# A change to a kernel

A Trainium2 kernel in Tile. Each change is traced through the code before it is run; then its result is given, and at the end why.

## The reference

~~~python
import math
import jax, jax.numpy as jnp
from jax import lax
import numpy as np
D_MODEL = 1024
BATCH = 1
SEQ = 2048
DEPTH = 1
D_MIX = D_MODEL
D_POOL = D_MIX // 2
D_SSM = D_MIX - D_POOL
POOL_WINDOWS = (2, 4, 8, 16)
N_POOL_GROUPS = len(POOL_WINDOWS)
POOL_GROUP = D_POOL // N_POOL_GROUPS
SSM_GROUP = 16
N_SSM_GROUPS = D_SSM // SSM_GROUP
SSM_STATE = 64
D_FF = -(-8 * D_MODEL // (3 * 256)) * 256
RMS_EPS = 1e-6
DT_MIN = 1e-3
DT_MAX = 1e-1
kernel_name = "hybrid_pool_s5_parallel_heads"
def rmsnorm(x, g):
    xf = x.astype(jnp.float32)
    y = xf * lax.rsqrt(jnp.mean(xf * xf, axis=-1, keepdims=True) + RMS_EPS)
    return y.astype(x.dtype) * g
def pool_mixer(u, w_pool, scale):
    b, l, _ = u.shape
    ug = u.astype(jnp.float32).reshape(b, l, N_POOL_GROUPS, POOL_GROUP)
    cs = jnp.cumsum(ug, axis=1)
    n_pos = jnp.arange(1, l + 1, dtype=jnp.float32)
    diffs = []
    for gi, w in enumerate(POOL_WINDOWS):
        c = cs[:, :, gi]
        lagged = jnp.pad(c, ((0, 0), (w, 0), (0, 0)))[:, :l]
        mean = (c - lagged) / jnp.minimum(n_pos, float(w))[None, :, None]
        diffs.append(mean - ug[:, :, gi])
    d = jnp.stack(diffs, axis=2)
    y = jnp.einsum('blgc,gcd->blgd', d, w_pool.astype(jnp.float32)).reshape(b, l, D_POOL)
    return (y * scale.astype(jnp.float32)).astype(u.dtype)
def _complex_affine_combine(e1, e2):
    a1r, a1i, b1r, b1i = e1
    a2r, a2i, b2r, b2i = e2
    ar = a2r * a1r - a2i * a1i
    ai = a2r * a1i + a2i * a1r
    br = a2r * b1r - a2i * b1i + b2r
    bi = a2r * b1i + a2i * b1r + b2i
    return ar, ai, br, bi
def ssm_mixer(u, lam_re, lam_im, log_dt, b_re, b_im, c_re, c_im, d_skip, w_glu, b_glu):
    f32 = jnp.float32
    bsz, l, _ = u.shape
    ug = u.astype(f32).reshape(bsz, l, N_SSM_GROUPS, SSM_GROUP)
    lr, li = lam_re.astype(f32), lam_im.astype(f32)
    dt = jnp.exp(log_dt.astype(f32))[:, None]
    mag = jnp.exp(lr * dt)
    abar_r = mag * jnp.cos(li * dt)
    abar_i = mag * jnp.sin(li * dt)
    den = lr * lr + li * li
    nr, ni = abar_r - 1.0, abar_i
    coef_r = (nr * lr + ni * li) / den
    coef_i = (ni * lr - nr * li) / den
    br, bi = b_re.astype(f32), b_im.astype(f32)
    bbar_r = coef_r[..., None] * br - coef_i[..., None] * bi
    bbar_i = coef_r[..., None] * bi + coef_i[..., None] * br
    bu_r = jnp.einsum('blgh,gph->blgp', ug, bbar_r)
    bu_i = jnp.einsum('blgh,gph->blgp', ug, bbar_i)
    a_r = jnp.broadcast_to(abar_r, (1, l, N_SSM_GROUPS, SSM_STATE))
    a_i = jnp.broadcast_to(abar_i, (1, l, N_SSM_GROUPS, SSM_STATE))
    _, _, s_r, s_i = lax.associative_scan(_complex_affine_combine, (a_r, a_i, bu_r, bu_i), axis=1)
    y = (jnp.einsum('blgp,ghp->blgh', s_r, c_re.astype(f32))
         - jnp.einsum('blgp,ghp->blgh', s_i, c_im.astype(f32))
         + d_skip.astype(f32) * ug).reshape(bsz, l, D_SSM)
    y = jax.nn.gelu(y)
    y = y * jax.nn.sigmoid(y @ w_glu.astype(f32) + b_glu.astype(f32))
    return y.astype(u.dtype)
def swiglu(h, w_gate, w_up, w_down):
    return (jax.nn.silu(h @ w_gate) * (h @ w_up)) @ w_down
def setup_inputs(seed: int = 0) -> dict:
    key = jax.random.key(seed)
    ks = jax.random.split(key, 24)
    f32 = jnp.float32
    nrm = lambda k, s, sc: jax.random.normal(k, s, f32) * sc
    res_scale = (2 * DEPTH) ** -0.5
    n_idx = jnp.arange(SSM_STATE, dtype=f32)
    lam_re = -0.5 + nrm(ks[5], (DEPTH, N_SSM_GROUPS, SSM_STATE), 0.01)
    lam_im = math.pi * n_idx[None, None, :] + nrm(ks[6], (DEPTH, N_SSM_GROUPS, SSM_STATE), 0.01)
    log_dt = jax.random.uniform(ks[7], (DEPTH, N_SSM_GROUPS), f32, math.log(DT_MIN), math.log(DT_MAX))
    return {
        "x": nrm(ks[0], (BATCH, SEQ, D_MODEL), 1.0),
        "norm_mix": 1.0 + nrm(ks[1], (DEPTH, D_MODEL), 0.02),
        "w_in": nrm(ks[2], (DEPTH, D_MODEL, D_MIX), D_MODEL ** -0.5),
        "w_pool": nrm(ks[3], (DEPTH, N_POOL_GROUPS, POOL_GROUP, POOL_GROUP), POOL_GROUP ** -0.5),
        "pool_scale": 1.0 + nrm(ks[4], (DEPTH, D_POOL), 0.02),
        "lam_re": lam_re,
        "lam_im": lam_im,
        "log_dt": log_dt,
        "b_re": nrm(ks[8], (DEPTH, N_SSM_GROUPS, SSM_STATE, SSM_GROUP), (2 * SSM_GROUP) ** -0.5),
        "b_im": nrm(ks[9], (DEPTH, N_SSM_GROUPS, SSM_STATE, SSM_GROUP), (2 * SSM_GROUP) ** -0.5),
        "c_re": nrm(ks[10], (DEPTH, N_SSM_GROUPS, SSM_GROUP, SSM_STATE), (2 * SSM_STATE) ** -0.5),
        "c_im": nrm(ks[11], (DEPTH, N_SSM_GROUPS, SSM_GROUP, SSM_STATE), (2 * SSM_STATE) ** -0.5),
        "d_skip": nrm(ks[12], (DEPTH, N_SSM_GROUPS, SSM_GROUP), 1.0),
        "w_glu": nrm(ks[13], (DEPTH, D_SSM, D_SSM), D_SSM ** -0.5),
        "b_glu": nrm(ks[14], (DEPTH, D_SSM), 0.01),
        "w_out": nrm(ks[15], (DEPTH, D_MIX, D_MODEL), D_MIX ** -0.5 * res_scale),
        "norm_ffn": 1.0 + nrm(ks[16], (DEPTH, D_MODEL), 0.02),
        "w_gate": nrm(ks[17], (DEPTH, D_MODEL, D_FF), D_MODEL ** -0.5),
        "w_up": nrm(ks[18], (DEPTH, D_MODEL, D_FF), D_MODEL ** -0.5),
        "w_down": nrm(ks[19], (DEPTH, D_FF, D_MODEL), D_FF ** -0.5 * res_scale),
        "norm_final": 1.0 + nrm(ks[20], (D_MODEL,), 0.02),
    }
def reference(x, norm_mix, w_in, w_pool, pool_scale, lam_re, lam_im, log_dt, b_re, b_im,
              c_re, c_im, d_skip, w_glu, b_glu, w_out, norm_ffn, w_gate, w_up, w_down,
              norm_final):
    h = x
    for i in range(DEPTH):
        u = rmsnorm(h, norm_mix[i]) @ w_in[i]
        u_pool, u_ssm = u[..., :D_POOL], u[..., D_POOL:]
        y_pool = pool_mixer(u_pool, w_pool[i], pool_scale[i])
        y_ssm = ssm_mixer(u_ssm, lam_re[i], lam_im[i], log_dt[i], b_re[i], b_im[i],
                          c_re[i], c_im[i], d_skip[i], w_glu[i], b_glu[i])
        h = h + jnp.concatenate([y_pool, y_ssm], axis=-1) @ w_out[i]
        h = h + swiglu(rmsnorm(h, norm_ffn[i]), w_gate[i], w_up[i], w_down[i])
    return rmsnorm(h, norm_final)
_drawn_inputs = setup_inputs
def setup_inputs(seed=0):
    import zlib
    import numpy as np
    out = dict(_drawn_inputs(seed))
    spreads = {}
    factors = {'norm_mix': 5.755,
     'pool_scale': 6.846,
     'lam_re': 64.0,
     'lam_im': 43.616,
     'log_dt': 44.56,
     'b_re': 61.28,
     'b_im': 62.256,
     'c_re': 62.248,
     'c_im': 61.488,
     'b_glu': 200.0,
     'norm_ffn': 16.771,
     'norm_final': 25.868}
    for name, (base, spread) in spreads.items():
        noise = np.random.default_rng([zlib.crc32(name.encode()), seed]).standard_normal(out[name].shape)
        drawn = base * np.exp(spread * noise) if base else spread * noise
        out[name] = __import__('jax').numpy.asarray(drawn.astype(out[name].dtype))
    for name, factor in factors.items():
        out[name] = (out[name] * factor).astype(out[name].dtype)
    return out
~~~

## The kernel

This version passes the check below. Parts that the changes do not touch are left out, as marked.

~~~python
import math
from collections import deque
from contextlib import ExitStack
import numpy as np
import concourse.bass as bass
import concourse.tile as tile
from concourse import mybir
from concourse._compat import with_exitstack
from concourse.masks import make_identity
F32 = mybir.dt.float32
F32R = mybir.dt.float32r
I32 = mybir.dt.int32
ALU = mybir.AluOpType
ACTF = mybir.ActivationFunctionType
MUL, ADD, SUB = ALU.mult, ALU.add, ALU.subtract
D = 1024
KD = D // 128
# ... lines 18 to 24 stand in the diff
        self.pool, self.free_ids, self.of = pool, deque(f"{tag}{i}" for i in range(n)), {}
        self.count = 0
    def __call__(self, shape, dt=F32):
# ... lines 28 to 34 left out
    def free(self, *ts):
        for t in ts:
            tag, _ = self.of.pop(id(t))
            self.free_ids.append(tag)
# ... lines 39 to 44 stand in the diff
    def _go(self, e, ap, a, b):
# ... lines 46 to 57 stand in the diff
        self.eng(e).tensor_tensor(out, a, b, op=op)
        self._cost(e, out)
    def ts(self, e, out, a, s0, s1, op0, op1=None):
        if op1 is None:
            self.eng(e).tensor_scalar(out, a, s0, None, op0=op0)
        else:
            self.eng(e).tensor_scalar(out, a, s0, s1, op0=op0, op1=op1)
        self._cost(e, out)
    def stt(self, e, out, a, s, b, op0, op1):
        self.eng(e).scalar_tensor_tensor(out=out, in0=a, scalar=s, in1=b, op0=op0, op1=op1)
        self._cost(e, out)
    def cp(self, e, out, a):
        self.eng(e).tensor_copy(out, a)
        self._cost(e, out)
    def act(self, out, a, func=ACTF.Copy, **kw):
        self.nc.scalar.activation(out=out, in_=a, func=func, **kw)
        self._go("a", out, 0.22, 0.83e-3)
# ... lines 75 to 84 stand in the diff
            s[0] = self.now if r is None else r
        except StopIteration:
            self.sides.remove(s)
    def poll(self):
# ... lines 89 to 94 stand in the diff
        n = 0
        while s in self.sides:
            self.poll()
            self.now += 0.25
            n += 1
            assert n < 4000, "a stream that cannot end"
    def until(self, cond):
        n = 0
        while not cond():
            self.poll()
            self.now += 0.25
            n += 1
            assert n < 4000, "a wait that cannot end"
    def run(self, gen):
# ... lines 109 to 111 left out
def hybrid_kernel(ctx: ExitStack, tc: tile.TileContext, x4, win, wpl, wglu, wout, wg, wu, wd, vecs, pinv,
                  prm, bep, bst, cst, dsk, out4):
    nc = tc.nc
    cpool = ctx.enter_context(tc.tile_pool(name="const", bufs=1))
    spool = ctx.enter_context(tc.tile_pool(name="slots", bufs=1))
    ppool = ctx.enter_context(tc.tile_pool(name="psum", bufs=1, space=bass.MemoryType.PSUM))
    dpool = ctx.enter_context(tc.tile_pool(name="dram", bufs=1, space=bass.MemoryType.DRAM))
    B, S, T = Slots(spool, "b", NB_), Slots(spool, "s", NS_), Slots(spool, "t", NT_)
    PS = Slots(ppool, "p", 8)
    fl = Flow(nc)
    tt, ts, stt, cp, act, mm = fl.tt, fl.ts, fl.stt, fl.cp, fl.act, fl.mm
    def bank():
        return PS([128, 512])
# ... lines 125 to 131 stand in the diff
    nwt = cpool.tile([128, 4, 4], F32, name="nwt")
    sgn = cpool.tile([128, 2], F32, name="sgn")
    psw = cpool.tile([128, 4], F32, name="psw")
    gmix, gffn, gfin = vec[:, 0:8], vec[:, 8:16], vec[:, 16:24]
    pscale, bglu = vec[:, 24:28], vec[:, 28:32]
# ... lines 137 to 140 left out
    def load(dst, src):
        nc.sync.dma_start(dst, src)
    def split(raw, hi, lo, g=None, e="v"):
        if g is None:
            act(hi, raw)
            tt(e, lo, raw, hi.bitcast(F32), SUB)
        else:
            act(hi, raw, scale=g)
            stt(e, lo, raw, g, hi.bitcast(F32), MUL, SUB)
    def sq_add(acc, src, first, e="g"):
        sq = S([128, 2, 512])
        act(sq, src, ACTF.Square)
        if first:
            return sq
        tt(e, acc, acc, sq, ADD)
        S.free(sq)
        return acc
    def rsqrt_cols(acc, idx, e="g"):
        s1 = T([128, 512])
        tt(e, s1, acc[:, 0, :], acc[:, 1, :], ADD)
        S.free(acc)
        yield max(fl.t["a"], fl.t[e]) + 0.5
        ps = bank()
        for j in range(4):
            mm(ps[:, j:j + 1], s1[:, j * 128:(j + 1) * 128], mean, True, True, 0.07)
        T.free(s1)
        a, y, h, hh = (nwt[:, i, :] for i in range(4))
        ts("v", a, ps[:, 0:4], EPS, None, ADD)
        PS.free(ps)
        ts("v", h.bitcast(I32), a.bitcast(I32), 1, None, ALU.logical_shift_right)
        ts("v", y.bitcast(I32), h.bitcast(I32), -1.0, float(0x5F3759DF), MUL, ADD)
        for i in range(3):
            tt("v", h, y, y, MUL)
            tt("v", h, h, a, MUL)
            ts("v", h, h, -0.5, 1.5, MUL, ADD)
            tt("v", rstd[:, idx, :] if i == 2 else y, y, h, MUL)
        yield fl.t["v"] + 1.5
    def rbank(idx):
        diag = T([128, 4, 128])
        for j in range(4):
            ts("v", diag[:, j, :], ident, rstd[:, idx, j:j + 1], None, MUL)
        yield fl.t["v"] + 0.3
        ps = bank()
        for j in range(4):
            mm(ps[:, j * 128:(j + 1) * 128], ones, diag[:, j, :], True, True, 0.22)
# ... lines 186 to 218 stand in the diff
        PS.free(ps)
        Rt[tb] = r
    def a_unit(key, tb, m, ps, last, after_q=None):
        hi, lo = whl[m]
        for q in range(4):
            xh, xl = xhl[key, tb, q]
            for i in range(2):
                k = 2 * q + i
                mm(ps, hi[:, k, :], xh[:, i, :], k == 0, False)
                mm(ps, hi[:, k, :], xl[:, i, :], False, False)
                mm(ps, lo[:, k, :], xh[:, i, :], False, k == 7)
            if last:
                S.free(*xhl.pop((key, tb, q)))
# ... lines 232 to 258 stand in the diff
        cur, prev = u, None
        for l in range(gi + 1):
            s = 1 << l
            yield from room(1, 3)
            nxt = S([128, 8, 128])
            hl = halo[:, gi, l, :]
            if s < 8:
                tt("g", nxt[:, s:8, :], cur[:, s:8, :], cur[:, 0:8 - s, :], ADD)
                tt("g", nxt[:, 0:s, 1:128], cur[:, 0:s, 1:128], cur[:, 8 - s:8, 0:127], ADD)
                tt("g", nxt[:, 0:s, 0], cur[:, 0:s, 0], hl[:, 8 - s:8], ADD)
            else:
                tt("g", nxt[:, :, 1:128], cur[:, :, 1:128], cur[:, :, 0:127], ADD)
                tt("g", nxt[:, :, 0], cur[:, :, 0], hl, ADD)
            if half == 0:
                cp("g", hl, cur[:, :, 127])
            if prev is not None:
                S.free(prev)
            cur = prev = nxt
            yield fl.t["g"] - 2.0
        if half == 0:
            tt("g", cur[:, :, 0:2], cur[:, :, 0:2], pin[:, gi], MUL)
        act(u, u, scale=float(w))
        tt("g", cur, cur, u, SUB)
# ... lines 282 to 306 stand in the diff
    def reduce_angle(a, n1):
        c1 = 6.28125
# ... lines 309 to 336 stand in the diff
        load(W[:, 0:3, :], prm)
        load(raw[:, 0:2], bep)
        bs = S([128, 2, 32, 16])
        load(bs, bst)
        cs_ = S([128, 2, 32, 16])
# ... lines 342 to 412 stand in the diff
        b_r, b_i = raw[:, 0], raw[:, 1]
        tt("g", raw[:, 2], cib, b_i, MUL)
        tt("g", bb[:, 0], crb, b_r, MUL)
        tt("g", bb[:, 0], bb[:, 0], raw[:, 2], SUB)
        tt("g", raw[:, 2], cib, b_r, MUL)
        tt("g", bb[:, 1], crb, b_i, MUL)
        tt("g", bb[:, 1], bb[:, 1], raw[:, 2], ADD)
# ... lines 420 to 435 stand in the diff
    def room(n, keep):
        while S.left() < n + keep:
            yield fl.now + 0.5
    def banks(n):
        while PS.left() < n + 2:
            yield fl.now + 0.5
    mats, tabs, made = {}, {}, set()
    def ssm_table(s, e, keep):
        yield from room(2, keep)
# ... lines 445 to 447 left out
        asn, acs = ss["asn"], ss["acs"]
        fs, fc = wide(asn[:, 0, q, :], 2, sh), wide(acs[:, 0, q, :], 2, sh)
# ... lines 450 to 462 left out
    def ssm_build(b, e, keep):
        yield from room(3, keep)
        pw, bb, bs, cs_ = ss["pw"], ss["bb"], ss["bs"], ss["cs"]
        Q = slice(4 * b, 4 * b + 4)
# ... lines 467 to 471 left out
        br, bi = wide(bb[:, 0, Q, :], 2, sh), wide(bb[:, 1, Q, :], 2, sh)
# ... lines 473 to 507 left out
        for h in range(2):
            ps = bank()
            for i in range(4):
                gg = 8 * b + 4 * h + i
                mm(ps[0:16, i * 128:i * 128 + 16], bs[:, 0, gg, :], cs_[:, 0, gg, :], True, True, 0.07)
                mm(ps[0:16, i * 128 + 16:(i + 1) * 128], bs[:, 0, gg, :],
# ... lines 514 to 516 left out
            tt("v", X[:, 4 * h:4 * h + 4, 0:16], pv[:, :, 0:16], ss["dd"][:, 8 * b + 4 * h:8 * b + 4 * h + 4, :], ADD)
# ... lines 518 to 520 left out
        for j in range(8):
            r = 7 - j
            load(T0[r * 16:(r + 1) * 16, :, 16 * j:128], X[:, :, 0:128 - 16 * j])
        S.free(X)
        mats[b] = (GT, CA, T0)
        yield fl.now + 3
    Ut = {}
    def ssm_load_u(b):
        while B.left() < 1:
            yield fl.now + 1.0
        U = B([128, 8, 256])
        v = us[b].rearrange("(g h) j a c -> j h g (a c)", h=16)
        for j in range(8):
            r = 7 - j
            load(U[r * 16:(r + 1) * 16], v[j])
        Ut[b] = U
        yield fl.now + 5
    def ssm_in(s):
        b, half = divmod(s, 2)
        while b not in mats or b not in Ut:
            yield fl.now + 0.5
        GT, U = mats[b][0], Ut[b]
        yield from banks(2)
        pr, pi = bank(), bank()
        for q in range(2):
            for ri, ps in ((0, pr), (1, pi)):
                for e in range(2):
                    mm(ps[64 * e:64 * e + 64, q * 256:(q + 1) * 256],
                       GT[:, 2 * half + q, ri, 64 * e:64 * e + 64], U[:, 4 * half + 2 * q + e, :], True, True, 0.22)
        vin[s] = (pr, pi)
        if half:
            S.free(GT)
    def ssm_out(s, st):
        b, half = divmod(s, 2)
        CA, T0 = mats[b][1:]
        U = Ut[b]
        for h in range(2):
            yield from banks(1)
            ps = bank()
            for i in range(2):
                g = 2 * h + i
                o = ps[:, i * 256:(i + 1) * 256]
                mm(o, T0[:, 4 * half + g, :], U[:, 4 * half + g, :], True, False, 0.44)
                mm(o, CA[:, 4 * half + g].rearrange("p l h -> p (l h)"), st[:, g, :], False, True, 0.44)
            act(U[:, 4 * half + 2 * h:4 * half + 2 * h + 2, :], ps.rearrange("p (g c) -> p g c", g=2),
                ACTF.Gelu_apprx_tanh)
            PS.free(ps)
            yield
        S.free(st)
        made.add(s)
        if half:
            mats.pop(b)
            S.free(CA, T0)
    vin = {}
    def ssm_lane(keep):
        for s in range(8):
            if s == 0:
                yield from ssm_in(0)
            while s not in tabs or s not in vin:
                yield fl.now + 0.5
            yield from room(3, keep)
            w, tmp, st = S([128, 2, 512]), S([128, 2, 512]), S([128, 4, 256])
            tab, rho = tabs[s], ss["rho"]
            pr, pi = vin.pop(s)
            c, sn = (tab[:, i].rearrange("p q c -> p (q c)") for i in range(2))
            tt("v", w[:, 0], pr, c, MUL)
            tt("v", tmp[:, 0], pi, sn, MUL)
            tt("v", w[:, 1], pi, c, MUL)
            tt("v", tmp[:, 1], pr, sn, MUL)
            PS.free(pr, pi)
            tt("v", w[:, 0], w[:, 0], tmp[:, 0], ADD)
# ... lines 592 to 607 stand in the diff
                tt("v", tmp[:, 1], w[:, 1 - i], sn, MUL)
# ... lines 609 to 617 stand in the diff
        v = ys[b].rearrange("(g h) j a c -> j h g (a c)", h=16)
        for j in range(8):
            load(v[j], U[j * 16:(j + 1) * 16])
        B.free(U)
    def ssm_tables(keep):
        for s in range(8):
            while len(tabs) > 2:
# ... lines 625 to 633 stand in the diff
            yield from ssm_build(b, e, keep)
        T.free(ss["bb"])
        S.free(ss["pw"], ss["bs"], ss["cs"])
    def ssm_io():
        for b in range(4):
            yield from ssm_load_u(b)
            if b:
                while not {2 * b - 2, 2 * b - 1} <= made:
                    yield fl.now + 0.5
                ssm_store(b - 1)
        while not {6, 7} <= made:
            yield fl.now + 0.5
# ... lines 646 to 655 stand in the diff
        while late and (late[0][0] in Rt or len(late) > n):
            tb = late[0][0]
            if tb not in Rt:
                fl.drain(st_side[tb])
            a1_out(*late.popleft())
    def a1_out(tb, mi, ps):
        st = T([128, 512])
        tt("v", st, ps, Rt[tb], MUL)
        PS.free(ps)
        load(us[mi][:, 4 * (tb % 2):4 * (tb % 2) + 4, tb // 2, :], st.rearrange("p (j c) -> p j c", j=4))
# ... lines 666 to 675 stand in the diff
           Rt[tb].rearrange("p (j c) -> p j c", j=4), MUL)
        PS.free(ps)
# ... lines 678 to 684 stand in the diff
            hooks.setdefault((tb, mi), []).append(lambda: f(*a))
# ... lines 686 to 692 stand in the diff
        for gi in range(4):
# ... lines 694 to 732 stand in the diff
        wr = {}
        def wo_load(m):
            wr[m] = S([128, 8, 128])
# ... lines 736 to 742 stand in the diff
                wo[m] = (S([128, 8, 128], F32R), S([128, 8, 128], F32R))
            split(raw, *wo[m][:2])
            S.free(raw)
        def gl_load(i):
            wr["g", i] = S([128, 2, 4, 128])
            for k in range(2):
                load(wr["g", i][:, k], wglu[2 * i + k])
        def gl_split(i):
            raw = wr.pop(("g", i))
            gl[i] = (S([128, 2, 4, 128], F32R), S([128, 2, 4, 128], F32R))
            split(raw, *gl[i])
            S.free(raw)
        yr, yh = {}, {}
        def y_load(tb, i):
            t = yr[tb, i] = S([128, 2, 512])
            for k in range(2):
                kk = 2 * i + k
# ... lines 760 to 773 left out
        def glu(tb):
            zh = {}
            for m in range(4):
                ps = bank()
                wh, wl = gl[m // 2]
# ... lines 779 to 798 left out
        def y_ssm(tb, keep=2):
# ... lines 800 to 808 left out
        def y_pool(tb, keep=2):
# ... lines 810 to 817 left out
        def h_in(tb, keep=2):
# ... lines 819 to 822 left out
        def w_part(tb, m, ks, ps):
            hi, lo = wo[m][:2]
# ... lines 825 to 839 left out
        def h2_make(idx, tb):
            ps = yield from rbank(idx)
            for q in range(4):
                hi, lo = S([128, 2, 512], F32R), S([128, 2, 512], F32R)
# ... lines 844 to 857 left out
        def h_store(tb):
            for q in range(4):
                load(hs[tb][q], ht[tb, q])
                S.free(ht.pop((tb, q)))
        def b_weights():
# ... lines 863 to 865 left out
            for n, t in enumerate(todo + [None]):
                if t is not None:
                    (ld, _), i = pick(t)
                    yield from room(1, 4)
                    ld(i)
# ... lines 871 to 877 stand in the diff
                    sp(i)
        for p in pool_sides[:4]:
            fl.drain(p)
        wprep = fl.side(b_weights())
        yp = fl.side(y_pool(0, 3))
        fl.drain(yp)
        early = []
        for m in range(5):
            fl.until(lambda: m in wo)
            early.append(bank())
            yield from w_part(0, m, range(4), early[m])
        for p in prep + ssm:
# ... lines 890 to 896 stand in the diff
        fl.drain(hin)
        fin = {}
        fr, fw = {}, {}
        def f_load(f, which):
            t = fr[f, which] = S([128, 1024])
            load(t, {"g": wg, "u": wu, "d": wd}[which][f])
        def f_split(f, which):
            raw = fr.pop((f, which))
            if which == "d":
                t = B([128, 2, 8, 128], F32R)
# ... lines 907 to 909 left out
            split(raw.rearrange("p (k c) -> p k c", k=8), *fw[f, which][:2])
# ... lines 911 to 917 left out
        for tb in range(4):
            nxt = []
            for m in range(8):
                if tb < 3:
# ... lines 922 to 925 left out
                    elif m == 5:
                        nxt.append(fl.side(h_in(tb + 1)))
# ... lines 928 to 933 left out
                fl.until(lambda: m in wo)
# ... lines 935 to 937 left out
                    ps, ks = bank(), range(8)
                yield from w_part(tb, m, ks, ps)
# ... lines 940 to 946 stand in the diff
            for n in nxt:
                fl.drain(n)
# ... lines 949 to 953 left out
        def gu_unit(f, tb, last):
            pg, pu = bank(), bank()
            for ps, which in ((pg, "g"), (pu, "u")):
                hi, lo = fw[f, which]
# ... lines 958 to 976 left out
        def down(g, tbs):
            for tb in tbs:
                for m in range(8):
                    ps = bank()
                    for i in range(2):
                        f = 2 * g + i
                        dh, dl = fw[f, "d"][:2]
# ... lines 984 to 1012 left out
        def ffn(hh, tbs, nxt):
# ... lines 1014 to 1066 left out
            if nxt:
                fl.drain(fin["h2", nxt[0]])
# ... lines 1069 to 1076 left out
        for s in list(fl.sides):
            fl.drain(s)
    with tc.manual_schedule():
# ... lines 1080 to 1083 left out
        nc.vector.memset(sgn[0:64, 0:1], 1.0)
        nc.vector.memset(sgn[64:128, 0:1], -1.0)
        nc.vector.memset(sgn[0:64, 1:2], -1.0)
        nc.vector.memset(sgn[64:128, 1:2], 1.0)
        fl.run(main())
def _layout(i):
    c = np.ascontiguousarray
# ... lines 1091 to 1098 stand in the diff
    def par(a):
        ep = a.reshape(16, 2, 64).transpose(1, 2, 0).reshape(128, 16)
        return np.concatenate([ep, np.concatenate([a.T, a.T], 0)], 1)
    ldt = np.broadcast_to(i["log_dt"][0][:, None], (32, 64))
    prm = np.stack([par(i["lam_re"][0]), par(i["lam_im"][0]), par(ldt)], 1)
    br, bi, cr, ci = i["b_re"][0], i["b_im"][0], i["c_re"][0], i["c_im"][0]
    ep = lambda a: a.reshape(16, 2, 64, 16).transpose(1, 2, 0, 3).reshape(128, 16, 16)
    bep = np.stack([ep(br), ep(bi)], 1)
    pb = lambda a: a.transpose(1, 0, 2)
    pc = lambda a: a.transpose(2, 0, 1)
    cat = np.concatenate
    bst = np.stack([cat([pb(br), pb(bi)], 0), cat([pb(bi), pb(br)], 0)], 1)
    cst = np.stack([cat([pc(cr), pc(ci)], 0), cat([pc(ci), pc(cr)], 0)], 1)
# ... lines 1112 to 1121 left out
def kernel(**inputs):
# ... lines 1123 to 1126 left out
    for name, a in _layout({n: np.asarray(a) for n, a in inputs.items()}).items():
        arrays[f"in_{name}_dram"] = a
        args.append(nc.dram_tensor(f"in_{name}_dram", a.shape, mybir.dt.from_np(a.dtype), kind="ExternalInput").ap())
# ... lines 1130 to 1134 left out
~~~

## The check

Each version is built for the chip and then run in the instruction-level simulator with its race detector on. The run must end, and the outputs must be finite and agree with the reference within bounds. A version can fail by a data race, a semaphore race, a deadlock, NaN or inf, wrong values, a read of memory that it has not written, or a refusal by the build. The simulator fills memory that was never written with NaN and refuses most reads of bytes that still belong to an earlier tile. Tile gives a tile its slot at its first write; tiles of one tag take their slots in the order in which the code first writes them, while other ready work may be reordered; a deadlock over slots is found when the kernel is built.

## Change 1, to the kernel above

~~~diff
--- before.py
+++ after.py
@@ -18,7 +18,7 @@
 FF = 2816
 NF = FF // 128
 EPS = 1e-6
-NB_, NS_, NT_ = 3, 44, 8
+NB_, NS_, NT_ = 2, 46, 8
 MAGIC = 12582912.0
 class Slots:
     def __init__(self, pool, tag, n):
@@ -39,6 +39,7 @@
     def left(self):
         return len(self.free_ids)
 class Flow:
+    BACK = 2.0
     def __init__(self, nc):
         self.nc, self.now, self.sides = nc, 0.0, []
         self.t = {"v": 0.0, "a": 0.0, "g": 0.0}
@@ -46,12 +47,12 @@
         n = 1
         for s in ap.shape[1:]:
             n *= s
-        self.t[e] = max(self.t[e], self.now) + a + b * n
+        self.t[e] = max(self.t[e], self.now) + max(a + b * n, 0.2)
     def eng(self, e):
         return {"v": self.nc.vector, "g": self.nc.gpsimd}[e]
     def _cost(self, e, out):
         if e == "v":
-            self._go("v", out, 0.08, 1.04e-3)
+            self._go("v", out, 0.11, 1.04e-3)
         else:
             self._go("g", out, 0.1, 2.17e-3)
     def tt(self, e, out, a, b, op):
@@ -75,10 +76,14 @@
     def mm(self, out, l, r, start, stop, us=0.217):
         self.nc.tensor.matmul(out, l, r, start=start, stop=stop)
         self.now += us
-    def side(self, gen):
-        s = [self.now, gen]
-        self.sides.append(s)
+    def side(self, gen, kind="v"):
+        s = [self.now, gen, kind]
+        self.sides.insert(0 if kind is None else len(self.sides), s)
         return s
+    def late(self, kind):
+        if kind == "v":
+            return max(self.t["v"], self.t["a"]) > self.now + self.BACK
+        return kind == "g" and self.t["g"] > self.now + 6.0
     def _step(self, s):
         try:
             r = next(s[1])
@@ -89,6 +94,8 @@
         for s in list(self.sides):
             n = 0
             while s in self.sides and s[0] <= self.now and n < 4:
+                if self.late(s[2]):
+                    break
                 self._step(s)
                 n += 1
     def drain(self, s):
@@ -125,7 +132,7 @@
     ident = cpool.tile([128, 128], F32, name="ident")
     ones = cpool.tile([128, 128], F32, name="ones")
     mean = cpool.tile([128, 1], F32, name="mean")
-    vec = cpool.tile([128, 32], F32, name="vec")
+    vec = cpool.tile([128, 64], F32, name="vec")
     pin = cpool.tile([128, 4, 8, 2], F32, name="pin")
     halo = cpool.tile([128, 4, 4, 8], F32, name="halo")
     rstd = cpool.tile([128, 12, 4], F32, name="rstd")
@@ -186,33 +193,39 @@
         T.free(diag)
         return ps
     xraw, xhl, whl = {}, {}, {}
+    def need(n):
+        fl.until(lambda: S.left() >= n)
     def x_load(key, tb, q):
+        need(1)
         xraw[key, tb, q] = S([128, 2, 512])
         load(xraw[key, tb, q], x4[tb][:, 2 * q:2 * q + 2, :])
     xacc = {}
     def x_split(key, tb, q):
         raw = xraw.pop((key, tb, q))
+        need(3)
         hi, lo = S([128, 2, 512], F32R), S([128, 2, 512], F32R)
         for i in range(2):
             g = gmix[:, 2 * q + i:2 * q + i + 1]
             split(raw[:, i, :], hi[:, i, :], lo[:, i, :], g)
         if key == 1:
-            xacc[tb] = sq_add(xacc.get(tb), raw, q == 0)
+            xacc[tb] = sq_add(xacc.get(tb), raw, q == 0, "v" if tb in (3, 0) else "g")
         S.free(raw)
         xhl[key, tb, q] = (hi, lo)
     wraw = {}
     def w_load(m):
+        need(1)
         wraw[m] = S([128, 8, 128])
         load(wraw[m], win[m])
     def w_split(m):
         raw = wraw.pop(m)
+        need(2)
         hi, lo = S([128, 8, 128], F32R), S([128, 8, 128], F32R)
         split(raw, hi, lo)
         S.free(raw)
         whl[m] = (hi, lo)
     Rt = {}
     def stats_x(tb):
-        yield from rsqrt_cols(xacc.pop(tb), tb)
+        yield from rsqrt_cols(xacc.pop(tb), tb, "v" if tb in (3, 0) else "g")
         ps = yield from rbank(tb)
         r = T([128, 512])
         act(r, ps)
@@ -232,27 +245,26 @@
                 if after_q:
                     after_q(q)
             yield
-    def phase_a(key, ms, nxt, unit_done, hooks):
-        for tb in range(4):
+    ORD = {1: (1, 2, 3, 0), 2: (0, 1, 2, 3)}
+    def phase_a(key, ms, unit_done, hooks):
+        for n in range(4):
+            tb = ORD[key][n]
             for mi, m in enumerate(ms):
                 last = mi == 3
-                if mi == 0 and key == 1 and tb == 0:
-                    st = None
-                for h in hooks.get((tb, mi), []):
+                for h in hooks.get((n, mi), []):
                     h()
-                if last and (tb < 3 or nxt is not None):
-                    kk, tn = (key, tb + 1) if tb < 3 else (nxt, 0)
-                    x_split(kk, tn, 0)
-                    def after(q, kk=kk, tn=tn):
+                after = None
+                if last and n < 3:
+                    tn = ORD[key][n + 1]
+                    x_split(key, tn, 0)
+                    def after(q, tn=tn):
                         if q < 3:
-                            x_split(kk, tn, q + 1)
-                else:
-                    after = None
+                            x_split(key, tn, q + 1)
                 ps = bank()
-                yield from a_unit(key, tb, m, ps, last, after)
-                unit_done(tb, mi, ps)
+                yield from a_unit(key, tb, m, ps, last and not (key == 1 and n == 3), after)
+                unit_done(n, tb, mi, ps)
     ut = {}
-    wplhl = {}
+    wplt = {}
     def pool_unit(gi, half):
         u = ut.pop((gi, half))
         w = 2 << gi
@@ -282,25 +294,18 @@
         S.free(u)
         d = cur
         yield fl.t["g"] + 0.3
-        yield from room(2, 3)
-        dh, dl = S([128, 8, 128], F32R), S([128, 8, 128], F32R)
-        split(d, dh, dl)
-        S.free(d)
-        yield max(fl.t["v"], fl.t["a"]) + 0.3
-        wh, wl = wplhl["h"], wplhl["l"]
         for jb in range(2):
             tb = 2 * half + jb
+            yield from banks(1)
             ps = bank()
-            a, b = dh[:, 4 * jb:4 * jb + 4, :], dl[:, 4 * jb:4 * jb + 4, :]
-            mm(ps, wh[:, gi, :], a, True, False)
-            mm(ps, wh[:, gi, :], b, False, False)
-            mm(ps, wl[:, gi, :], a, False, True)
+            mm(ps, wplt["w"][:, gi, :], d[:, 4 * jb:4 * jb + 4, :], True, True, 0.86)
             y = T([128, 512])
             act(y, ps, scale=psw[:, gi:gi + 1])
             PS.free(ps)
             load(yps[gi][tb], y)
             T.free(y)
-        S.free(dh, dl)
+            yield
+        S.free(d)
     ss = {}
     def wide(ap, axis, shape):
         return ap.unsqueeze(axis).to_broadcast(shape)
@@ -309,28 +314,36 @@
         r = 2 * math.pi - c1
         c2 = float(np.float32(round(r * 2 ** 20) / 2 ** 20))
         c3 = r - c2
-        ts("v", n1, a, 1.0 / (2 * math.pi), MAGIC, MUL, ADD)
-        ts("v", n1, n1, -MAGIC, None, ADD)
+        k = n1[1]
+        n1 = n1[0]
+        ts("g", n1, a, 1.0 / (2 * math.pi), MAGIC, MUL, ADD)
+        ts("g", n1, n1, -MAGIC, None, ADD)
         for c in (c1, c2, c3):
-            stt("v", a, n1, -c, a, MUL, ADD)
-        ts("v", a, a, 3.1415925, -3.1415925, ALU.min, ALU.max)
+            ts("g", k, n1, c, None, MUL)
+            tt("g", a, a, k, SUB)
+            yield
+        ts("g", a, a, 3.1415925, -3.1415925, ALU.min, ALU.max)
     def exp_poly(dst, src, n1, r, p):
-        ts("v", r, src, -87.0, 88.0, ALU.max, ALU.min)
-        ts("v", n1, r, 1.0 / math.log(2.0), MAGIC, MUL, ADD)
-        ts("v", n1, n1, -MAGIC, None, ADD)
+        ts("g", r, src, -87.0, 88.0, ALU.max, ALU.min)
+        ts("g", n1, r, 1.0 / math.log(2.0), MAGIC, MUL, ADD)
+        ts("g", n1, n1, -MAGIC, None, ADD)
         hi = 0.693359375
-        stt("v", r, n1, -hi, r, MUL, ADD)
-        stt("v", r, n1, -(math.log(2.0) - hi), r, MUL, ADD)
-        ts("v", dst.bitcast(I32), n1, 127.0, 8388608.0, ADD, MUL)
-        ts("v", p, r, 1.0 / 5040, None, MUL)
-        for k in range(6, 0, -1):
-            stt("v", p, p, 1.0 / math.factorial(k), r, ADD, MUL)
-        stt("v", dst, p, 1.0, dst, ADD, MUL)
+        for c in (hi, math.log(2.0) - hi):
+            ts("g", p, n1, c, None, MUL)
+            tt("g", r, r, p, SUB)
+        yield
+        ts("g", dst.bitcast(I32), n1, 127.0, 8388608.0, ADD, MUL)
+        ts("g", p, r, 1.0 / 5040, 1.0 / 720, MUL, ADD)
+        for k in range(5, -1, -1):
+            tt("g", p, p, r, MUL)
+            ts("g", p, p, 1.0 / math.factorial(k), None, ADD)
+            yield
+        tt("g", dst, p, dst, MUL)
     def sincos(a, sn, cs):
         act(sn, a, ACTF.Sin)
         act(cs, a, ACTF.Sin, scale=0.5)
-        tt("v", cs, cs, cs, MUL)
-        ts("v", cs, cs, -2.0, 1.0, MUL, ADD)
+        tt("g", cs, cs, cs, MUL)
+        ts("g", cs, cs, -2.0, 1.0, MUL, ADD)
     def ssm_params():
         W = S([128, 20, 48])
         raw = S([128, 4, 16, 16])
@@ -342,71 +355,71 @@
         load(cs_, cst)
         ds = cpool.tile([16, 32], F32, name="ds")
         load(ds, dsk)
-        yield fl.now + 8
+        yield fl.now + 5
         lr, li, ld = W[:, 0], W[:, 1], W[:, 2]
         dt, ex, n1, r, p = W[:, 3], W[:, 4:6], W[:, 6:8], W[:, 8:10], W[:, 10:12]
         f = lambda t: t.rearrange("p a b -> p (a b)")[:, 0:64]
-        exp_poly(dt, ld, n1[:, 0], r[:, 0], p[:, 0])
-        yield fl.t["v"] - 4
+        yield from exp_poly(dt, ld, n1[:, 0], r[:, 0], p[:, 0])
         a = f(ex)
         th = W[:, 12]
-        tt("v", a[:, 0:48], lr, dt, MUL)
-        ts("v", a[:, 48:64], a[:, 0:16], 8.0, None, MUL)
-        tt("v", th, li, dt, MUL)
+        tt("g", a[:, 0:48], lr, dt, MUL)
+        ts("g", a[:, 48:64], a[:, 0:16], 8.0, None, MUL)
+        tt("g", th, li, dt, MUL)
+        yield from reduce_angle(th, (n1[:, 0], n1[:, 1]))
+        ang_, asc = S([128, 2, 512]), S([128, 2, 2, 16, 16])
+        ang, an1 = ang_[:, 0], ang_[:, 1]
+        asn, acs = asc[:, 0], asc[:, 1]
+        fa = lambda t: t.rearrange("p a b c -> p (a b c)")
+        tt("g", ang.rearrange("p (a q i) -> p a q i", a=2, i=16),
+           th[:, 0:16].unsqueeze(1).unsqueeze(3).to_broadcast([128, 2, 16, 16]),
+           vec[:, 32:64].rearrange("p (a i) -> p a i", a=2).unsqueeze(2).to_broadcast([128, 2, 16, 16]), MUL)
+        an2 = S([128, 512])
+        yield from reduce_angle(ang, (an1, an2))
+        S.free(an2)
         e = f(W[:, 13:15])
-        exp_poly(e, a, f(n1), f(r), f(p))
-        reduce_angle(th, n1[:, 0])
-        yield fl.t["v"] - 4
-        ang_, asc = S([128, 2, 2, 16, 16]), S([128, 2, 2, 16, 16])
-        ang, an1, asn, acs = ang_[:, 0], ang_[:, 1], asc[:, 0], asc[:, 1]
-        for i in range(16):
-            ts("v", ang[:, 0, :, i], th[:, 0:16], 8.0 * i, None, MUL)
-            ts("v", ang[:, 1, :, i], th[:, 0:16], 128.0 * i, None, MUL)
-        yield fl.t["v"] - 4
-        fa = lambda t: t.rearrange("p a b c -> p (a b c)")
-        reduce_angle(fa(ang), fa(an1))
-        yield fl.t["v"] - 4
+        yield from exp_poly(e, a, f(n1), f(r), f(p))
         sn, cs = W[:, 15], W[:, 16]
         sincos(th, sn, cs)
-        sincos(fa(ang), fa(asn), fa(acs))
+        sincos(ang, fa(asn), fa(acs))
         S.free(ang_)
         pw = S([128, 2, 48, 9])
         pr, pi = pw[:, 0], pw[:, 1]
         nc.vector.memset(pr[:, :, 0], 1.0)
         nc.vector.memset(pi[:, :, 0], 0.0)
-        tt("v", pr[:, :, 1], e[:, 0:48], cs, MUL)
-        tt("v", pi[:, :, 1], e[:, 0:48], sn, MUL)
-        yield fl.t["v"] - 4
+        tt("g", pr[:, :, 1], e[:, 0:48], cs, MUL)
+        tt("g", pi[:, :, 1], e[:, 0:48], sn, MUL)
+        yield
         nr, den, t1, cr, ci = W[:, 3], W[:, 4], W[:, 5], W[:, 6], W[:, 7]
         ni = pi[:, :, 1]
-        ts("v", nr, pr[:, :, 1], -1.0, None, ADD)
-        tt("v", den, lr, lr, MUL)
-        tt("v", t1, li, li, MUL)
-        tt("v", den, den, t1, ADD)
+        ts("g", nr, pr[:, :, 1], -1.0, None, ADD)
+        tt("g", den, lr, lr, MUL)
+        tt("g", t1, li, li, MUL)
+        tt("g", den, den, t1, ADD)
         nc.vector.reciprocal(den, den)
-        tt("v", cr, nr, lr, MUL)
-        tt("v", t1, ni, li, MUL)
-        tt("v", cr, cr, t1, ADD)
-        tt("v", cr, cr, den, MUL)
-        tt("v", ci, ni, lr, MUL)
-        tt("v", t1, nr, li, MUL)
-        tt("v", ci, ci, t1, SUB)
-        tt("v", ci, ci, den, MUL)
-        yield fl.t["v"] - 4
+        tt("g", cr, nr, lr, MUL)
+        tt("g", t1, ni, li, MUL)
+        tt("g", cr, cr, t1, ADD)
+        tt("g", cr, cr, den, MUL)
+        yield
+        tt("g", ci, ni, lr, MUL)
+        tt("g", t1, nr, li, MUL)
+        tt("g", ci, ci, t1, SUB)
+        tt("g", ci, ci, den, MUL)
         tmp = S([128, 2, 48, 4])
         for n in (1, 2, 4):
             o, i_ = slice(n + 1, 2 * n + 1), slice(1, n + 1)
             sh = [128, 48, n]
             br, bi = wide(pr[:, :, n], 2, sh), wide(pi[:, :, n], 2, sh)
             t0, t1_ = tmp[:, 0, :, 0:n], tmp[:, 1, :, 0:n]
-            tt("v", t0, pr[:, :, i_], br, MUL)
-            tt("v", t1_, pi[:, :, i_], bi, MUL)
-            tt("v", pr[:, :, o], t0, t1_, SUB)
-            tt("v", t0, pr[:, :, i_], bi, MUL)
-            tt("v", t1_, pi[:, :, i_], br, MUL)
-            tt("v", pi[:, :, o], t0, t1_, ADD)
+            tt("g", t0, pr[:, :, i_], br, MUL)
+            tt("g", t1_, pi[:, :, i_], bi, MUL)
+            tt("g", pr[:, :, o], t0, t1_, SUB)
+            yield
+            tt("g", t0, pr[:, :, i_], bi, MUL)
+            tt("g", t1_, pi[:, :, i_], br, MUL)
+            tt("g", pi[:, :, o], t0, t1_, ADD)
+            yield
         S.free(tmp)
-        yield fl.t["v"] - 4
         sh = [128, 16, 16]
         crb, cib = wide(cr[:, 0:16], 2, sh), wide(ci[:, 0:16], 2, sh)
         bb = T([128, 2, 16, 16])
@@ -420,16 +433,16 @@
         S.free(raw)
         yield fl.t["g"] - 2
         sh = [128, 32, 16]
-        ts("v", ci[:, 16:48], ci[:, 16:48], sgn[:, 1:2], None, MUL)
+        ts("g", ci[:, 16:48], ci[:, 16:48], sgn[:, 1:2], None, MUL)
         tt("g", bs[:, 1], bs[:, 1], wide(ci[:, 16:48], 2, sh), MUL)
         tt("g", bs[:, 0], bs[:, 0], wide(cr[:, 16:48], 2, sh), MUL)
         tt("g", bs[:, 0], bs[:, 0], bs[:, 1], ADD)
-        ts("v", cs_[:, 0], cs_[:, 0], sgn[:, 0:1], None, MUL)
+        ts("g", cs_[:, 0], cs_[:, 0], sgn[:, 0:1], None, MUL)
         dd = bs[0:16, 1]
         cp("g", dd, wide(ds, 2, [16, 32, 16]))
         tt("g", dd, dd, ident[0:16, 0:16].unsqueeze(1).to_broadcast([16, 32, 16]), MUL)
         rho = cpool.tile([128, 16], F32, name="rho")
-        cp("v", rho, e[:, 48:64])
+        cp("g", rho, e[:, 48:64])
         S.free(W)
         ss.update(pw=pw, bb=bb, bs=bs, cs=cs_, dd=dd, rho=rho, asn=asn, acs=acs, asc=asc)
         yield max(fl.t["g"], fl.t["v"])
@@ -592,16 +605,16 @@
             tt("v", w[:, 1], w[:, 1], tmp[:, 1], SUB)
             nc.gpsimd.memset(st[:, :, 0], 0.0)
             if s < 7:
-                fl.side(ssm_in(s + 1))
-            yield fl.t["v"] - 2
+                fl.side(ssm_in(s + 1), None)
+            yield
             for i in range(2):
                 for q in range(2):
                     z = w[:, i, q * 256:(q + 1) * 256]
                     nc.vector.tensor_tensor_scan(
                         out=z, data0=rho[:, 2 * s + q:2 * s + q + 1].to_broadcast([128, 256]), data1=z,
                         initial=0.0, op0=MUL, op1=ADD)
-                    fl.t["v"] += 0.6
-            yield fl.t["v"] - 2
+                    fl.t["v"] += 0.66
+            yield
             f = lambda t, e: t[64 * e:64 * e + 64].rearrange("p (q c) -> p q c", q=2)[:, :, 0:255]
             for i in range(2):
                 tt("v", tmp[:, 0], w[:, i], c, MUL)
@@ -609,9 +622,9 @@
                 for e in range(2):
                     tt("v", st[64 * i:64 * i + 64, e::2, 1:256], f(tmp[:, 0], e), f(tmp[:, 1], e),
                        ADD if i else SUB)
-                yield fl.t["v"] - 2
+                yield
             S.free(w, tmp, tabs.pop(s))
-            o = fl.side(ssm_out(s, st))
+            o = fl.side(ssm_out(s, st), None)
             o[0] = fl.t["v"] + 0.5
     def ssm_store(b):
         U = Ut.pop(b)
@@ -625,9 +638,10 @@
                 yield fl.now + 0.5
             yield from ssm_table(s, "g", keep)
         S.free(ss["asc"])
-    def ssm_prep(e, keep, streams):
+    def ssm_prep(e, keep, prep):
         yield from ssm_params()
-        streams.append(fl.side(ssm_tables(keep)))
+        prep[0][2] = "v"
+        prep.append(fl.side(ssm_tables(keep), "g"))
         for b in range(4):
             while len(mats) > 1:
                 yield fl.now + 0.5
@@ -646,10 +660,10 @@
         yield fl.t["a"] + 0.3
         ssm_store(3)
     late = deque()
-    def a1_done(tb, mi, ps):
+    def a1_done(n, tb, mi, ps):
         late.append((tb, mi, ps))
         a1_flush(4)
-        if tb == 3:
+        if n == 3:
             S.free(*whl.pop(4 + mi))
             w_split(3 - mi)
     def a1_flush(n):
@@ -666,10 +680,11 @@
         T.free(st)
     st_side = {}
     pool_sides = []
-    def a2_done(tb, mi, ps):
+    def a2_done(n, tb, mi, ps):
         half, jb = divmod(tb, 2)
         gi = 3 - mi
         if jb == 0:
+            need(1)
             ut[gi, half] = S([128, 8, 128])
         u = ut[gi, half]
         tt("v", u[:, 4 * jb:4 * jb + 4, :], ps.rearrange("p (j c) -> p j c", j=4),
@@ -678,7 +693,7 @@
         if mi == 3:
             T.free(Rt.pop(tb))
         if jb == 1:
-            pool_sides.append(fl.side(pool_unit(gi, half)))
+            pool_sides.append(fl.side(pool_unit(gi, half), "g"))
     def main():
         hooks = {}
         def at(tb, mi, f, *a):
@@ -686,7 +701,7 @@
         w_load(4)
         load(vec, vecs)
         for q in range(4):
-            x_load(1, 0, q)
+            x_load(1, 1, q)
         for m in (5, 6, 7):
             w_load(m)
         load(pin, pinv)
@@ -694,39 +709,37 @@
             nc.gpsimd.tensor_scalar(psw[:, gi:gi + 1], pscale[:, gi:gi + 1], 0.5 / (1 << gi), None, op0=MUL)
         w_split(4)
         for q in range(4):
-            x_split(1, 0, q)
-        st_side[0] = fl.side(stats_x(0))
+            x_split(1, 1, q)
+        st_side[1] = fl.side(stats_x(1), None)
+        fl.now += 7.0
         w_split(5)
         at(0, 1, w_split, 6)
         at(0, 2, w_split, 7)
-        for tb in range(4):
-            kk, tn = (1, tb + 1) if tb < 3 else (2, 0)
-            for q in range(4):
-                at(tb, 1 if q < 2 else 2, x_load, kk, tn, q)
-            if tb:
-                hooks.setdefault((tb, 0), []).insert(0, lambda tb=tb: st_side.__setitem__(tb, fl.side(stats_x(tb))))
-        prep = []
-        at(0, 1, lambda: prep.append(fl.side(ssm_prep("v", 5, prep))))
+        for n in range(4):
+            if n < 3:
+                for q in range(4):
+                    at(n, 2 if q < 2 else 3, x_load, 1, ORD[1][n + 1], q)
+            if n:
+                tb = ORD[1][n]
+                hooks.setdefault((n, 0), []).insert(0, lambda tb=tb: st_side.__setitem__(tb, fl.side(stats_x(tb), None)))
+        prep, ssm = [], []
+        at(0, 1, lambda: prep.append(fl.side(ssm_prep("v", 5, prep), "g")))
         for i in range(4):
             at(3, i, w_load, 3 - i)
         def wpl_load():
-            wplhl["raw"] = S([128, 4, 128])
-            load(wplhl["raw"], wpl)
-        def wpl_split():
-            t = S([128, 2, 4, 128], F32R)
-            wplhl.update(h=t[:, 0], l=t[:, 1], t=t)
-            split(wplhl["raw"], t[:, 0], t[:, 1])
-            S.free(wplhl.pop("raw"))
+            wplt["w"] = T([128, 4, 128])
+            load(wplt["w"], wpl)
         at(3, 2, wpl_load)
-        at(3, 3, wpl_split)
-        yield from phase_a(1, (4, 5, 6, 7), 2, a1_done, hooks)
+        at(3, 3, lambda: ssm.extend([fl.side(ssm_io(), None), fl.side(ssm_lane(2))]))
+        yield from phase_a(1, (4, 5, 6, 7), a1_done, hooks)
         a1_flush(0)
-        ssm = [fl.side(ssm_io()), fl.side(ssm_lane(2))]
         hooks.clear()
+        for q in range(4):
+            xhl[2, 0, q] = xhl.pop((1, 0, q))
         for tb in range(3):
             for q in range(4):
-                at(tb, 1 if q < 2 else 2, x_load, 2, tb + 1, q)
-        yield from phase_a(2, (3, 2, 1, 0), None, a2_done, hooks)
+                at(tb, 2 if q < 2 else 3, x_load, 2, tb + 1, q)
+        yield from phase_a(2, (3, 2, 1, 0), a2_done, hooks)
         for m in range(4):
             S.free(*whl.pop(m))
         wo, gl = {}, {}
@@ -736,7 +749,7 @@
             load(wr[m], wout[m])
         def wo_split(m):
             raw = wr.pop(m)
-            if m > 4:
+            if m > 5:
                 t = B([128, 2, 8, 128], F32R)
                 wo[m] = (t[:, 0], t[:, 1], t)
             else:
@@ -871,7 +884,7 @@
                 if n:
                     (_, sp), i = pick(todo[n - 1])
                     yield fl.now + 1.5
-                    if i > 4:
+                    if i > 5:
                         while B.left() < 1:
                             yield fl.now + 0.5
                     yield from room(2, 3)
@@ -890,7 +903,7 @@
             fl.drain(p)
         for p in pool_sides:
             fl.drain(p)
-        S.free(wplhl.pop("t"))
+        T.free(wplt.pop("w"))
         ysm = fl.side(y_ssm(0))
         hin = fl.side(h_in(0))
         fl.drain(ysm)
@@ -940,7 +953,7 @@
                 w_done(tb, m, ps)
                 if tb == 3:
                     ws_ = wo.pop(m)
-                    S.free(*ws_) if m <= 4 else B.free(ws_[2])
+                    S.free(*ws_) if m <= 5 else B.free(ws_[2])
             for i in range(4):
                 S.free(*yh.pop((tb, i)))
             fin[tb] = fl.side(h_finish(tb))
@@ -1091,8 +1104,10 @@
     x = i["x"].reshape(2, 128, 2, 4, 8, 128).transpose(0, 2, 5, 4, 3, 1).reshape(4, 128, 8, 512)
     cols = lambda w, k: w.reshape(k, 128, -1, 128).transpose(2, 1, 0, 3)
     vec = lambda v: v.reshape(-1, 128).T
+    steps = np.arange(16, dtype=np.float32)
     vecs = np.concatenate([vec(i["norm_mix"][0]), vec(i["norm_ffn"][0]), vec(i["norm_final"]),
-                           vec(i["pool_scale"][0]), vec(i["b_glu"][0])], 1)
+                           vec(i["pool_scale"][0]), vec(i["b_glu"][0]),
+                           np.broadcast_to(np.concatenate([8.0 * steps, 128.0 * steps]), (128, 32))], 1)
     pos = (np.arange(8)[:, None] + 8 * np.arange(2)[None, :] + 1).astype(np.float32)
     pinv = np.stack([np.float32(2 << g) / np.minimum(pos, np.float32(2 << g)) for g in range(4)]).astype(np.float32)
     pinv = np.broadcast_to(pinv, (128, 4, 8, 2))
~~~

### Trace

1. Inventory, in diff order.
- `NB_, NS_, NT_`: 3,44,8 become 2,46,8 (tags b, s, t).
- `Flow`: costs change, sides gain a `kind`, and `late` throttles.
- `vec` widens from 32 to 64 columns.
- `x_load`, `x_split`, `w_load`, `w_split` gain `need`; tb 3 and 0 sum squares on "v".
- `phase_a` visits blocks by `ORD`; block 0's `xhl` passes from key 1 to key 2.
- `pool_unit` uses one plain F32 matmul per bank, with `wplt` in a t slot.
- `reduce_angle`, `exp_poly` and most of `ssm_params` move to "g"; the angle grid comes from `vec[:, 32:64]`.
- `ssm_lane`, `ssm_prep`, `a1_done`, `a2_done` and the hooks change sides and indices; `ssm_io` starts at hook (3,3).
- `wo` m=5 moves from b to s slots; `_layout` adds the step columns.

2. Space. A b tile is [128,8,256] F32, 8192 B; s is 4096; t is 2048. Before: 24576 + 180224 + 16384 = 221184. After: 16384 + 188416 + 16384 = 221184. Visible constants before: ident 512, ones 512, mean 4, vec 128, pin 256, halo 512, rstd 192, nwt 64, sgn 8, psw 16, ds 128, rho 64 = 2396; after, 2524. The new visible sum is 223708 of the 229376 bytes of 224 KiB. The Trainium skill's SBUF page gives about 208 KiB usable after descriptor scratch, yet the passing version already sits above that, so the builder's limit is higher here. Growth is 128 B. Some constants may be in the omitted lines 137-140.

3. Flow. `side` stores `[now, gen, kind]`, so `prep[0][2] = "v"` addresses the kind. Hook (0,1) appends to `prep` before `ssm_prep` runs, so index 0 exists. `poll` walks `list(self.sides)`, so `insert(0, ...)` inside a step is safe. Can `late` starve a side? It compares engine time with `now`, and `drain` and `until` add 0.25 each round, so the throttle lets go. Does `need` re-enter a running generator? Its callers are hooks, `phase_a`, `after`, `a1_done`, `a2_done` and `main`, none a polled side.

4. Block order. n=0 is tb 1: `x_load(1, 1, q)` and `x_split(1, 1, q)` come first and `st_side[1]` is set. At n=0, loads for tb 2 sit at mi 2 (q 0,1) and mi 3 (q 2,3); hooks run before `x_split(key, tn, 0)`, and `after` splits q 1 to 3. At n=2 the same is done for tb 0. At n=3 `last` is false for mi 3, so (1,0,q) survives and `xhl[2, 0, q] = xhl.pop((1, 0, q))` renames all four. Phase 2 n=0 frees them under key 2. The hi/lo values depend on `gmix` only, which is the same. `Rt[0]` is popped only in `a2_done`.

5. `xacc[0]` has four squares by the end of n=2; hook (3,0) then starts `stats_x(0)`, so the sum is complete. `sq_add` and `rsqrt_cols` use "v" for the same two blocks, SBUF only.

6. Early `ssm_io`. Question: can `ssm_load_u(0)` read `us[0]` before `a1_out(0, 0, ps)` is emitted? Hook (3,3) follows three units of 24 matmuls at 0.217, about 15.6. `stats_x(0)` waits for the square backlog (perhaps 5), then the Newton run of fifteen small ops at 0.2 plus 1.5, then four diagonal ops plus 0.3: about 12 in all. It has kind None, so it is stepped first and unthrottled. If `Rt[0]` exists by `unit_done` of mi 2, `a1_flush(4)` emits (0,0), (0,1) and (0,2) before the hook. The margin is about 3, and it shrinks if `ssm_build` queues a long "v" chunk. That chunk is in omitted lines 473-507, so this stays open: a miss would read tb 0's part of `us[0]` unwritten.

7. `us[1]`: loaded at least 5 later; by step 6's estimate already flushed. `us[2]` waits for `{0, 1} <= made` and a free b slot; `us[3]` is later still. Each `U` is freed by `ssm_store(b - 1)` before the next load, so two b slots serve this stream.

8. b slots afterwards. `if m > 5` in `wo_split`, `if i > 5` in `b_weights` and `if m <= 5` at the free agree: m 6 and 7 take two slots, m 5 two s slots. `f_split` takes b for "d"; a pair f = 2g, 2g+1 fits two slots. Its guard is in omitted lines 1014-1066. Previously m 5 to 7 filled all three, so the full-pool state is not new.

9. Angles. `ang` viewed as [128,2,16,16] gets th[q] × step[a,i]; `vec[:, 32:64]` holds 8·i then 128·i from `_layout`, loaded by `load(vec, vecs)`, whose DRAM shape follows the array. This equals the removed 16-trip loop. `an1` is `ang_[:, 1]`, `an2` a fresh tile written by `ts("g", k, n1, c, ...)` before being read. Subtracting n1·c matches the former multiply-add: n1 stays below about 1000 and c1, c2 have few bits, so the products stay exact.

10. `exp_poly`: p = r/5040 + 1/720, then k = 5..0 multiplies by r and adds 1/k!, ending at 1/0! = 1. The old form ended with the same degree-7 sum. `dst` takes its exponent before the final multiply, and `p` as scratch is overwritten after use. `e` is computed later, but `a`, W 4-5, is untouched until `den`, after `e`.

11. GpSimd operands: all moved operations touch SBUF tiles (`W`, `pw`, `ang_`, `asc`, `an2`, `tmp`, `cs_`, `rho`, and `vec` and `sgn` as inputs). The Trainium skill's PSUM page bars GpSimd from PSUM, and none of these names is a bank. `rsqrt_cols` keeps its `ps[:, 0:4]` read on "v".

12. Pool. `d` is F32 [128,4,128] per half block, 512 columns into one bank, start and stop True; the Trainium skill's TensorE page allows a 128×512 moving operand for all dtypes. `wplt["w"]` is loaded at (3,2), before any `a2_done`. `S.free(d)` follows both matmuls, `T.free(wplt.pop("w"))` follows the drains.

13. t slots at n=3: three `Rt`, `bb`, `wplt`, one of s1/diag, r and st: at most 8. Phase 2: four `Rt`, `bb`, `wplt`, one y. Fits. s slots held by main peak near 25 (whl 8, xhl 8, raw 4, new pair 2, ut 3), leaving about 21 for the sides.

14. Banks. `ssm_in` needs four free; `early` holds five of eight before `ssm` is drained. If `ssm_in(7)` were still pending, three free banks would never satisfy it and the assertion would fire. That ordering existed before; the lane now starts a unit earlier, though `late` throttles it. The printed lines do not time it exactly.

15. Weighing. No printed line gives a certain fault. The riskiest new access is the load of `us[0]`, closed by `a1_flush(4)` after mi 2 provided `Rt[0]` is present; second is the bank wait in step 14. Arithmetic, names and slot lifetimes agree, so the forecast is a pass with residual doubt over those two timings.

Verdict before the run: it passes the check (chance of passing: 68 in 100).

### Result

The version produced NaN or inf.

~~~text
NonfiniteError: us0_76 has 16384 nan elements, 50%
~~~

## Trying a fix

Step 6 found this fault and left it open. `us0_76` is `us[0]`; one `load` of `v[j]` moves 16 x 8 x 256 = 32768 elements, so 16384 NaN is one half `a`, block 0's. `ssm_load_u` needs a signal from `a1_out` that block 0 is written.

~~~diff
--- before.py
+++ after.py
@@ -538,6 +538,8 @@
         mats[b] = (GT, CA, T0)
         yield fl.now + 3
-    Ut = {}
+    Ut, fed = {}, set()
     def ssm_load_u(b):
+        while b not in fed:
+            yield fl.now + 0.5
         while B.left() < 1:
             yield fl.now + 1.0
@@ -678,4 +680,6 @@
         PS.free(ps)
         load(us[mi][:, 4 * (tb % 2):4 * (tb % 2) + 4, tb // 2, :], st.rearrange("p (j c) -> p j c", j=4))
+        if tb == 0:
+            fed.add(mi)
         T.free(st)
     st_side = {}
~~~

`ORD[1]` ends with block 0 and `late` is first in, first out, so `fed` holds `mi` only after all four stores of `us[mi]` are emitted. The wait ends at the latest with `a1_flush(0)` and holds no b slot. No tile is added. Starting the stream later could leave `ssm_in(7)` waiting for four banks while `early` holds five, step 14's risk; the failing version at least built. A fault hidden behind the NaN remains possible. Chance of passing: 77 in 100.

The patched version passed the check.

The run confirms that holding back `ssm_load_u` until `fed` holds `b` ends the NaN; that the missing half was block 0's is still read from the code, and that `us0_76` is `us[0]` from its name, since the line that allocates it is left out. The patch cures the fault and was not run on a chip. It gives up the input stream's head start before block 0's stores, while the hook at (3,3) stays. `fed` marks block 0 alone, so it relies on `ORD[1]` ending in 0.

## Why change 1 failed

Program order decides, by the code: a load emitted ahead of a store gets no dependency on it, since none can run backwards. The original kernel ran `a1_flush(0)` before creating `ssm_io`; the hook took that order away, and `ssm_load_u` itself tested only `B.left() < 1`. A chip would be harmed too: it would read whatever old bytes `us[0]` held (not run).

The trace in hindsight. Step 6 found the right place and left it open, then step 15 called it "closed by `a1_flush(4)` after mi 2 provided `Rt[0]` is present". No printed line guarantees that proviso, and the NaN shows that it did not hold: had `Rt[0]` been present at the third flush, block 0's store to `us[0]` would have been emitted before the hook. The margin of about 3 came from summed cost-model times.

That sum omitted `w_split(3 - mi)` in `a1_done`, which at n = 3 puts a 1024-element subtraction on "v" after each unit, 0.11 + 1.06 = 1.17. Two of these precede the third flush, and `stats_x` yields on `fl.t["v"]` more than once. It also left out any wait between a side becoming due and being polled.

The stronger test needed no timing: the removed line placed `ssm_io` after `a1_flush(0)`, which showed that a guard had been lost.

Step 7 rested `us[1]` on the same estimate and is equally unproved; the guard in the patched version covers each `b`. The patch leaves the code of step 14's bank wait alone but can shift its timing; the patched version passed, so that wait ended.

To carry over. When the code that reads a buffer is started earlier than the code that emitted its last writes, look for a condition or a fixed program order that shows those writes emitted first; an estimated time margin between generators does not order them.
